# A change to a kernel

A Trainium2 kernel in raw Bass. Each change is traced through the code before it is run; then its result is given, and at the end why.

## The inputs

From the reference program:

~~~python
D_MODEL = 1024
BATCH = 1
SEQ = 256
DEPTH = 2
REL_BUCKETS = 32
REL_MAX_EXACT = 16
REL_MAX_DIST = 128
ATTN_HEADS = 8
GLA_HEADS = 4
GLA_DK = 64
GLA_DV = 128
GLA_RANK = 16
GLA_TAU = 16.0
GLA_CHUNK = 64
SWA_HEADS = ATTN_HEADS
SWA_KV_HEADS = 2
SWA_DH = 64
SWA_WINDOW = 128
MOBA_HEADS = ATTN_HEADS
MOBA_KV_HEADS = 2
MOBA_DH = 128
MOBA_BLOCK = 256
MOBA_TOPK = 3
MOBA_Q_CHUNK = 32
EPS = 1e-6
A_WIDTH = GLA_HEADS * GLA_DV
B_WIDTH = SWA_HEADS * SWA_DH
C_WIDTH = MOBA_HEADS * MOBA_DH
EVEN_WIDTH = A_WIDTH + B_WIDTH
EVEN_SPLITS = (GLA_HEADS * GLA_DK, GLA_HEADS * GLA_DK, A_WIDTH, GLA_RANK, A_WIDTH,
               B_WIDTH, SWA_KV_HEADS * SWA_DH, SWA_KV_HEADS * SWA_DH, B_WIDTH)
EVEN_COLS = 2832
ODD_SPLITS = (C_WIDTH, MOBA_KV_HEADS * MOBA_DH, MOBA_KV_HEADS * MOBA_DH, C_WIDTH)
ODD_COLS = 2560
N_EVEN = (DEPTH + 1) // 2
N_ODD = DEPTH // 2
PLE_DIM = 256
N_EVEN_2 = (DEPTH + 1) // 2
N_ODD_2 = DEPTH // 2
DA_HEADS = 4
DA_HEAD_DIM = 64
ROPE_THETA = 500000.0
def setup_inputs(seed=0):
    out = dict(first_inputs(seed))
    for name, value in second_inputs(seed + 1).items():
        if name != "x":
            out[name + "_2"] = value
    for name, value in third_inputs(seed + 2).items():
        if name != "x":
            out[name + "_3"] = value
    return out
def setup_inputs(seed=0):
    import zlib
    import numpy as np
    out = dict(_drawn_inputs(seed))
    spreads = {}
    factors = {'c_ln_b_2': 2.748,
     'attn_norm_g_3': 2.7,
     'mla_q_norm_g_3': 8.0,
     'mla_kv_norm_g_3': 8.0,
     'ffn_norm_g_3': 4.087,
     'final_norm_g_3': 2.979}
    for name, (base, spread) in spreads.items():
        noise = np.random.default_rng([zlib.crc32(name.encode()), seed]).standard_normal(out[name].shape)
        drawn = base * np.exp(spread * noise) if base else spread * noise
        out[name] = jnp.asarray(drawn.astype(out[name].dtype))
    for name, factor in factors.items():
        out[name] = (out[name] * factor).astype(out[name].dtype)
    return out
~~~

## The kernel

This version passes the check below. Parts that the changes do not touch are left out, as marked.

~~~python
import concourse.bass as bass
from concourse import mybir
F32 = mybir.dt.float32
F32R = mybir.dt.float32r
I32 = mybir.dt.int32
U32 = mybir.dt.uint32
ALU = mybir.AluOpType
ACT = mybir.ActivationFunctionType
AX_X = mybir.AxisListType.X
ENG = mybir.EngineType
ds = bass.ds
P = 128
D = 1024
KT = D // P
SEQ = 256
NT = SEQ // P
# ... lines 17 to 20 left out
RING = 3
# ... lines 22 to 25 left out
NEXP = 8
TOPK3 = 64
NEG = -1.0e30
SLOTS = 128
# ... lines 30 to 32 left out
TWO = (P, P)
THREE = (P, P, META)
N_IN1, N_OUT, N_ODD, N_IN2, N_CIN, N_IN3 = 11, 4, 10, 12, 8, 10
# ... lines 36 to 42 stand in the diff
SPREAD = 1280
SCR = WORK - D
def layout(*fields):
# ... lines 46 to 50 left out
CONSTS, N_CONST = layout(
    ("ident", P), ("tri", P), ("same", P), ("half", 2), ("tril", P), ("causal", P + SEQ),
    ("causal3", P + META + KEYS3), ("cos16", 48), ("sin16", 48), ("cos32", 96), ("sin32", 96), ("experts", NEXP),
    ("upto", P), ("slots", SLOTS), ("tokens", NT))
# ... lines 55 to 60 left out
class Prog:
    def __init__(self, e, step):
        self.e, self.own = e, step
        self.sent, self.passed = {}, {}
        self.chunk = self.again = 0
    def other_way(self):
        other = Prog(self.e, self.own)
        other.sent, other.passed = dict(self.sent), dict(self.passed)
        other.chunk, other.again = self.chunk, AHEAD + MOE_CHUNKS
        return other
    def tell(self, ins, sem):
        ins.then_inc(sem, 1)
        self.sent[sem.num] = self.sent.get(sem.num, 0) + 1
    def told(self, sem):
        return sem, self.sent[sem.num]
    def next(self, sem, by=1):
        self.passed[sem.num] = self.passed.get(sem.num, 0) + by
        return sem, self.passed[sem.num]
    def step(self, ins):
        self.tell(ins, self.own)
    def join(self):
        self.e.wait_ge(*self.told(self.own))
def last_layer(X):
    return 1 + NEXP + (NEXP if X.again else 0)
class Flow:
    def __init__(self, nc, name):
        def sem(what):
            return nc.alloc_semaphore(f"{name}_{what}")
# ... lines 89 to 92 left out
        self.chosen, self.product, self.part_high, self.part_low = (
            sem("chosen"), sem("product_made"), sem("part_high"), sem("part_low"))
        self.weighted, self.w_turned, self.gates_made, self.spread_made, self.kept = (
# ... lines 96 to 105 stand in the diff
    "expert_stored zero_stored rows_stored0 rows_stored1 scale_spread scaled scored small_made small_out soft spatial_done spatial_loaded "
    "spread squared states summed tokens_stored topped turned units_read var_made var_sq weighed wsn_ready x_first x_last "
    "xs_act xs_dve z_made z_scaled").split()
class Kernel:
    def __init__(self, nc, args, out):
# ... lines 111 to 113 left out
        self.ring = buf("ring", [P, RING, CHUNK])
# ... lines 115 to 119 left out
        self.wide = buf("wide", [P, 2, D])
        self.h = buf("h", [P, NT, D])
# ... lines 122 to 124 left out
        self.mix = buf("mix", [P, NT, D])
# ... lines 126 to 131 left out
        self.small = buf("small", [P, 256])
        self.both_gains = self.small[:, 224:240]
        self.ps = nc.alloc_psum_tensor("ps", [P, 8, 512], F32)
# ... lines 135 to 140 stand in the diff
        self.main = Flow(nc, "chunk")
        self.rows_gathered = [nc.alloc_semaphore(f"rows_gathered{u}") for u in range(2)]
        self.s = {name: nc.alloc_semaphore(name) for name in SIGNALS}
        self.steps = {x: nc.alloc_semaphore(f"{x}_steps") for x in ("act", "dve", "pool")}
    def const(self, name, rows=P):
        at, width = CONSTS[name]
        return self.consts[0:rows, at:at + width]
# ... lines 148 to 152 left out
    def row(self, name):
        at, width = ROWS[name]
        return self.rows[:, at:at + width]
    def area(self, at, *shape):
        n = 1
        for x in shape:
            n *= x
        v = self.work[:, at:at + n]
        names = "abcd"[:len(shape)]
        return v if len(shape) == 1 else v.rearrange(f"p ({' '.join(names)}) -> p {' '.join(names)}",
                                                     **dict(zip(names, shape)))
    def tokens(self, lo, width):
# ... lines 165 to 167 left out
    def mix_tile(self, t, rows):
        return self.mix[0:rows, t, :]
def stream_part(k, flow, first, last, offset):
    sp, stream = k.nc.sync, k.a["stream"]
    def load(n, turn):
        for half in range(2):
            if type(turn) is not int or n >= RING:
                sp.wait_ge(flow.split, turn * (2 * RING) + (2 * (n - RING) + half + 1))
            cols = slice(half * HALF, (half + 1) * HALF)
            sp.dma_start(k.ring[:, n % RING, cols], stream[turn * RING + (n + offset), half, :, :]).then_inc(
# ... lines 178 to 184 left out
        with k.nc.Fori(0, turns, engines=(ENG.SP,)) as r:
# ... lines 186 to 190 left out
def split_high(A, k, flow, c, i=0, halves=(0, 1)):
    slot = c % RING
    for half in halves:
        cols = slice(half * HALF, (half + 1) * HALF)
        A.e.wait_ge(flow.landed[slot][half], i * 16 + (c // RING + 1) * 16)
        if half == 0 and (type(i) is not int or c >= RING):
            A.e.wait_ge(flow.used, i * RING + (c + 1 - RING))
        A.e.copy(k.high[:, slot, cols], k.ring[:, slot, cols]).then_inc(flow.high_made, 1)
def split_low(V, k, flow, c, i=0, halves=(0, 1)):
    slot = c % RING
# ... lines 201 to 205 left out
def wait_split(T, flow, c, i=0):
    T.e.wait_ge(flow.split, i * (2 * RING) + (2 * c + 2))
def weights(k, c, lo, n):
    slot = c % RING
    return k.high[:, slot, lo:lo + n], k.low[:, slot, lo:lo + n]
def times(T, out, x, w, start, stop, **more):
    T.e.matmul(out, x[0], w[0], start=start, stop=False, **more)
    T.e.matmul(out, x[0], w[1], start=False, stop=False, **more)
    return T.e.matmul(out, x[1], w[0], start=False, stop=stop, **more)
def split_high_next(A, k, c, halves=(0, 1)):
    if c < k.n_chunks + A.again:
        split_high(A, k, k.main, c, 0, halves)
def split_low_next(V, k, c, halves=(0, 1)):
# ... lines 219 to 221 left out
    step = 2 if sum(tiles) <= 256 else 1
    return [range(k0, min(k0 + step, k_tiles)) for k0 in range(0, k_tiles, step)]
def turn_pe(T, k, src, tiles, k_tiles, freed="parts_low", at=0):
# ... lines 225 to 242 left out
def turn_act(A, k, tiles, k_tiles, high, gain=None, at=0, k0=0):
# ... lines 244 to 251 left out
def turn_dve(V, k, tiles, k_tiles, dst, gain=None, at=0, k0=0):
# ... lines 253 to 265 left out
def newton(V, k, out, var, scratch, done=None):
# ... lines 267 to 291 left out
        ins = T.e.transpose(k.ps[:, 4 + b, (n * NT + t) * P:(n * NT + t + 1) * P], k.h[:, t, kt * P:(kt + 1) * P],
                            k.const("ident"))
    return ins
def turn_pair(T, k, b, turned="turned"):
    turn_columns(T, k, b, 0)
    T.tell(turn_columns(T, k, b, 1), k.s[turned])
def turn_first(T, k, turned="turned"):
    turn_pair(T, k, 0, turned)
    turn_pair(T, k, 1, turned)
def turn_last(T, k, t, turned="turned"):
    for b in (2, 3):
        ins = turn_columns(T, k, b, t)
# ... lines 304 to 306 left out
    turn_dve(V, k, TWO, 4, k.xT, gain, at=4)
# ... lines 308 to 367 left out
        ins = A.e.activation(k.work[:, SCR + t * 512:SCR + (t + 1) * 512], k.h[:, t, cols], ACT.Square,
                             accum_out=squares_of(k, 0)[:, 2 * half + t:2 * half + t + 1])
# ... lines 370 to 382 left out
def deferred_act(A, k, gain, sem, first, last, twice=False, start=False):
    turn_act(A, k, TWO, 4, k.xT[0], gain, at=4)
    if start:
        split_high(A, k, k.main, A.chunk)
    A.e.wait_ge(sem, A.passed.get(sem.num, 0) + first)
# ... lines 388 to 414 left out
def scale_twice_dve(V, k, ahead=None):
# ... lines 416 to 418 left out
        ins = V.e.tensor_tensor(gained[:, t, :], k.h[:, t, :], k.wide[:, 0, :], ALU.mult)
# ... lines 420 to 437 left out
def load_row_act(A, k, name):
    at = WIDE_ROWS.index(name)
    A.e.dma_start(k.wide[:, 0, :], k.a["wide_rows"][:, at * D:(at + 1) * D].to_broadcast([P, D])).then_inc(
# ... lines 441 to 458 left out
    V.tell(V.e.tensor_scalar(meta_of(k), meta_of(k), r, None, ALU.mult), k.s["normed"])
def meta_pe(T, k):
    T.e.wait_ge(*T.next(k.s["normed"]))
    for kt in range(KT):
        ins = T.e.transpose(k.ps[:, 7, kt * META:(kt + 1) * META], meta_of(k)[:, kt * P:(kt + 1) * P],
                            k.const("ident", META)[:, 0:META])
# ... lines 465 to 477 left out
class Round:
    def __init__(self, k, c0, u0, n, i=0):
        par = n % 2
        self.n, self.i, self.e, self.first, self.last = n, i, n // FG, n % FG == 0, n % FG == FG - 1
# ... lines 482 to 489 left out
    def count(self):
# ... lines 491 to 504 left out
def dense_pe(T, k, u):
    high, low = k.xT
    flow, c0 = k.main, T.chunk
    acts = hidden_of(k)[2]
    sem, parts = k.s["added"], k.s["parts_low"]
# ... lines 510 to 515 left out
    def first():
# ... lines 517 to 555 left out
    T.e.wait_ge(*T.next(k.s["diagonal"]))
    for t in range(NT):
        ins = T.e.matmul(k.ps[:, 6, t * P:(t + 1) * P], k.const("tril")[:, P - 1:P].to_broadcast([P, P]),
                         scale_rows(k)[1][:, t, :], start=True, stop=True)
# ... lines 560 to 578 left out
        T.tell(sums(1, t, 0, c, stop=True), k.s["ffn_made"])
    sums(0, 0, 1, c)
    T.tell(sums(1, 0, 1, c, stop=True), k.s["ffn_made"])
    sums(0, 1, 1, c)
    T.e.wait_ge(*T.next(k.s["ffn_added"], 2))
# ... lines 584 to 589 left out
def skip_split(A, k, flow, c, i=0):
    if type(i) is not int or c < k.n_chunks + A.again:
        split_high(A, k, flow, c, i)
def skip_split_low(V, k, flow, c, i=0):
# ... lines 594 to 596 left out
    flow, c0 = k.main, A.chunk
# ... lines 598 to 625 left out
def dense_dve(V, k, u):
    flow, c0 = k.main, V.chunk
    places, sums, (high, low) = hidden_of(k)
    spread, diagonal = scale_rows(k)
# ... lines 630 to 641 left out
        ins = V.e.tensor_scalar(diagonal[:, t, :], k.const("ident"), scale_of(k)[:, t:t + 1], None, ALU.mult)
# ... lines 643 to 712 left out
def heads_made_first(T, k, jobs, n):
    T.e.wait_ge(k.s["heads_v"], jobs.base["heads_v"] + (n + 1) // 2)
    if n > 1:
        T.e.wait_ge(k.s["heads_a"], jobs.base["heads_a"] + n // 2)
# ... lines 717 to 730 left out
            V.tell(V.e.tensor_copy(*job_copy(k, banks, n, jobs[n])), k.s["heads_v"])
# ... lines 732 to 809 left out
        ins = A.e.activation(L, L, ACT.Exp, bias=nmax[:, s, t:t + 1], accum_out=total[:, s, t:t + 1])
    if a.sink is not None:
        ins = A.e.activation(extra[:, s, :], nmax[:, s, :], ACT.Exp, bias=a.sink(s))
# ... lines 813 to 821 left out
    ins = A.e.copy(k.probT[:, h % 2, 0:3, :].rearrange("p b w -> p (b w)"), k.ps[:, bank, at:at + 3 * P])
    if a.meta:
        ins = A.e.copy(k.probM[0:META, h % 2, :, :].rearrange("p b w -> p (b w)"), a.meta_rows(k))
# ... lines 825 to 838 left out
        ins = V.e.tensor_reduce(nmax[:, s, t:t + 1], a.logits_of(k, s, t), AX_X, ALU.max, negate=True)
# ... lines 840 to 844 left out
        ins = V.e.tensor_scalar(nmax[:, s, :], extra[:, s, :], -1.0, None, ALU.mult)
# ... lines 846 to 861 left out
    ins = V.e.tensor_tensor(a.out(h), got, total[:, h, :].unsqueeze(2).to_broadcast([P, NT, a.dv]), ALU.mult)
# ... lines 863 to 865 left out
        ins = V.e.tensor_tensor(a.out(h), a.out(h), a.gate(h), ALU.mult)
# ... lines 867 to 871 left out
def set_up_act(A, k):
# ... lines 873 to 875 left out
    A.e.dma_start(e.down, a["gla_down"]).then_inc(s["down_loaded"], 16)
# ... lines 877 to 899 left out
        ins = T.e.matmul(k.ps[0:8, 6 + kind, 0:BIAS], k.small[0:33, 192:200], bucket[:, kind, 0:BIAS],
                         start=True, stop=True)
    T.tell(ins, k.s["bias_made"])
def bias_vectors_act(A, k):
    A.e.wait_ge(*A.next(k.s["bias_made"]))
# ... lines 905 to 916 left out
def load_bias_act(A, k, kind):
    A.e.wait_ge(k.s[f"rows_stored{kind}"], 16)
    for t in range(NT):
        src = bass.AP(tensor=k.bias_rows.tensor, offset=kind * 8 * BIAS + 255 - t * P,
                      ap=[[2 * 8 * BIAS - 1, P], [BIAS, 8], [1, (t + 1) * P]])
        A.e.dma_start(bias_of(k)[:, :, t * P:(2 * t + 1) * P], src).then_inc(k.s["bias_loaded"], 16)
def chunk_pe(T, k, m, tiles, after=None, within=None, bank=None):
# ... lines 924 to 944 left out
def evac_act(A, k, dst, m, func=None, at=None, r=None, bank=None):
# ... lines 946 to 949 left out
        ins = A.e.activation(dst[:, :, at:at + CW], got, func or ACT.Copy)
# ... lines 951 to 955 left out
def half_pe(T, k, n, part):
    c, t, bank = T.chunk, n % NT, n % 3
    high, low = k.xT
    if part == 0:
        wait_split(T, k.main, c)
        if n >= 3:
            T.e.wait_ge(*T.next(k.s["added"]))
# ... lines 963 to 965 left out
        ins = times(T, k.ps[:, bank, :], x, weights(k, c, kt * 512, 512), kt == 0, kt == 3)
# ... lines 967 to 972 left out
def half_dve(V, k, n):
    t, cols = n % NT, slice(512 * (n // 2 % 2), 512 * (n // 2 % 2 + 1))
    if t == 0:
        V.e.wait_ge(*V.next(k.s["half_made"]))
# ... lines 977 to 979 left out
    V.tell(V.e.tensor_tensor(k.h[:, t, cols], k.h[:, t, cols], k.ps[:, n % 3, :], ALU.add), k.s["added"])
def last_halves_pe(T, k, router=False):
    added = k.s["added"]
# ... lines 983 to 985 left out
    T.e.wait_ge(added, T.passed[added.num] + 2)
# ... lines 987 to 1047 left out
    def out(self, k, h):
        return k.ps[:, 4 + h % 2, h // 2 * SEQ:(h // 2 + 1) * SEQ]
# ... lines 1050 to 1065 left out
def down_pe(T, k, g):
    T.e.wait_ge(*T.next(k.s["down_split"]))
    for kt in range(KT):
        w = tuple(part[:, kt, :] for part in g.down_parts)
        ins = times(T, k.ps[0:16, 2, 0:SEQ], w, (k.xT[0][:, kt, 0:SEQ], k.xT[1][:, kt, 0:SEQ]), kt == 0, kt == KT - 1)
    T.tell(ins, k.s["down_made"])
def gate_pe(T, k, g):
    T.e.wait_ge(*T.next(k.s["down_ready"]))
    for t in range(NT):
        ins = T.e.matmul(k.ps[:, 3, t * 256:(t + 1) * 256], g.downT[:, t * P:(t + 1) * P], g.up, start=True, stop=True)
# ... lines 1076 to 1085 left out
def gla_scores_pe(T, k, g):
    heads_made(T, k)
    T.e.wait_ge(*T.next(k.s["kd_made"]))
# ... lines 1089 to 1115 left out
def even_pe(T, k):
# ... lines 1117 to 1136 left out
    def after5(t):
        if t == 0:
            T.e.wait_ge(*T.next(k.s["cleared"]))
# ... lines 1140 to 1149 left out
    def after10(t):
        if t == 0:
            T.e.wait_ge(*T.next(k.s["copied"]))
            T.e.wait_ge(k.s["evac"], T.passed[k.s["evac"].num] + 1)
            jobs.pe(T, k, range(2))
        if t == 1:
            heads_made_first(T, k, jobs, 2)
            T.e.wait_ge(*T.next(k.s["bias_loaded"], 32))
# ... lines 1158 to 1162 left out
    turn_pe(T, k, k.mix_tile, TWO, 4, at=1)
# ... lines 1164 to 1177 left out
def even_act(A, k):
# ... lines 1179 to 1182 left out
    evac_act(A, k, g.pr, 0, r=r)
    A.e.wait_ge(*A.next(s["down_made"]))
    A.tell(A.e.copy(g.downT, k.ps[0:16, 2, 0:SEQ]), s["down_ready"])
# ... lines 1186 to 1190 left out
    A.step(A.e.activation(g.t1, g.t1, ACT.Exp, scale=-1.0))
    A.join()
    A.tell(A.e.activation(g.t1, g.t1, ACT.Ln, bias=1.0), s["logged"])
    evac_act(A, k, g.pr, 1, r=r)
# ... lines 1195 to 1197 left out
    evac_act(A, k, g.pr, 2, r=r)
# ... lines 1199 to 1201 left out
    A.e.activation(g.t2, g.b, ACT.Exp, scale=-1.0)
# ... lines 1203 to 1205 left out
    A.tell(A.e.activation(g.t3, g.t3, ACT.Exp), s["ends"])
    evac_act(A, k, g.pr, 3, r=r)
# ... lines 1208 to 1210 left out
    evac_act(A, k, g.pr, 4, ACT.Silu, r=r)
    split_high_next(A, k, 7)
    evac_act(A, k, g.pr, 5, ACT.Silu, r=r)
# ... lines 1214 to 1219 stand in the diff
    A.tell(ins, s["copied"])
    split_high_next(A, k, 9)
    evac_act(A, k, g.pr, 7, ACT.Silu, r=r)
# ... lines 1223 to 1225 left out
    evac_act(A, k, g.pr, 8, r=r)
    split_high_next(A, k, 11)
    evac_act(A, k, g.pr, 9, r=r)
    jobs_act(A, k, g.swa_jobs, SWA_BANKS, range(2))
    split_high_next(A, k, 12)
    evac_act(A, k, g.pr, 10, r=r)
    jobs_act(A, k, g.swa_jobs, SWA_BANKS, range(2, 3))
    turn_act(A, k, TWO, 4, k.xT[0], at=1)
# ... lines 1234 to 1244 left out
def even_dve(V, k):
    g, ps, s = Even(k), k.ps, k.s
# ... lines 1247 to 1252 left out
        ins = V.e.scalar_tensor_tensor(g.t2[:, t, :], g.z[:, t, :], scale_of(k)[:, t:t + 1], g.b_up, ALU.mult, ALU.add)
# ... lines 1254 to 1268 left out
    V.e.wait_ge(*V.next(s["ends"]))
    V.tell(V.e.tensor_tensor(g.kd, g.key, g.t3, ALU.mult), s["kd_made"])
# ... lines 1271 to 1273 left out
    V.e.wait_ge(*V.next(s["gla_scored"]))
    V.e.wait_ge(*V.told(s["cleared"]))
    mask = k.const("tri").bitcast(U32).unsqueeze(1).to_broadcast([P, NT, P])
    for h in range(4):
        ins = V.e.copy_predicated(g.attT[:, h], mask, g.out(k, h).rearrange("p (t c) -> p t c", t=NT))
# ... lines 1279 to 1293 left out
    V.e.wait_ge(*V.next(s["copied"]))
# ... lines 1295 to 1302 left out
    V.e.wait_ge(*V.next(s["bias_loaded"], 32))
# ... lines 1304 to 1306 left out
    turn_dve(V, k, TWO, 4, k.xT, at=1)
    V.e.wait_ge(s["evac"], evac + 8)
    V.chunk = 11
# ... lines 1310 to 1335 left out
def odd_pe(T, k):
# ... lines 1337 to 1351 left out
    def after(m, t):
        if t == 0:
            if m == 7:
                T.e.wait_ge(*T.next(k.s["bias_loaded"], 32))
# ... lines 1356 to 1360 left out
        chunk_pe(T, k, m, TWO, lambda t, m=m: after(m, t), lambda m=m: turn_heads(m))
# ... lines 1362 to 1423 left out
def odd_dve(V, k):
# ... lines 1425 to 1433 left out
    V.e.wait_ge(*V.next(k.s["bias_loaded"], 32))
# ... lines 1435 to 1465 left out
def block1_act(A, k):
    deferred_act(A, k, "norm0", k.s["x_first"], 48, 0, start=True)
    A.e.wait_ge(k.s["down_loaded"], 16)
# ... lines 1469 to 1475 left out
def block1_dve(V, k):
# ... lines 1477 to 1481 left out
    V.e.wait_ge(*V.next(k.s["down_high"]))
# ... lines 1483 to 1522 left out
def before_attention_act(A, k):
    A.e.wait_ge(*A.next(k.s["angles_made"]))
# ... lines 1525 to 1594 left out
def mixer_pe(T, k):
# ... lines 1596 to 1614 left out
    def after10(t):
        if t == 1:
            T.e.wait_ge(*T.next(k.s["conv_z"]))
# ... lines 1618 to 1628 left out
    T.e.wait_ge(*T.next(k.s["conv_low"]))
    last_halves_pe(T, k)
def mixer_act(A, k):
# ... lines 1632 to 1660 left out
    A.e.wait_ge(*A.next(k.s["conv_made"]))
# ... lines 1662 to 1666 left out
def mixer_dve(V, k):
# ... lines 1668 to 1677 left out
    V.e.wait_ge(*V.next(k.s["angled"]))
# ... lines 1679 to 1724 left out
    V.e.wait_ge(*V.next(k.s["conv_high"]))
# ... lines 1726 to 1776 left out
def ple_act(A, k, gain, twice=False):
# ... lines 1778 to 1803 left out
    added = A.passed.get(k.s["prod_out"].num, 0)
    A.e.wait_ge(k.s["prod_out"], added + 2)
# ... lines 1806 to 1821 left out
    def out(n):
        cols = slice(n * CW, (n + 1) * CW)
        V.e.wait_ge(k.s["evac"], evac + n + 1)
        if n < 3:
            V.e.wait_ge(*V.next(k.s["prod"]))
        else:
            V.e.wait_ge(k.main.used, c0 + 3)
        V.step(V.e.tensor_tensor(tmp[:, n], k.ps[:, 4 + n, :].rearrange("p (t w) -> p t w", t=NT), gate[:, :, cols],
                                 ALU.mult))
        V.join()
        V.tell(V.e.tensor_tensor(k.h[:, 0:NT, cols], k.h[:, 0:NT, cols], tmp[:, n], ALU.add), k.s["prod_out"])
# ... lines 1833 to 1889 left out
def spatial_act(A, k):
# ... lines 1891 to 1897 left out
    for slot, name in enumerate(("lng", "lnb")):
        at = WIDE_ROWS.index(name)
        A.e.dma_start(k.wide[:, slot, :], k.a["wide_rows"][:, at * D:(at + 1) * D].to_broadcast([P, D])).then_inc(
# ... lines 1901 to 1908 left out
    A.e.wait_ge(*A.next(k.s["centred"]))
# ... lines 1910 to 1929 left out
def spatial_dve(V, k):
    z, wsT, scr, normed_v = spatial_of(k)
    vv = z[:, :, D:2 * D]
# ... lines 1933 to 1940 left out
    V.tell(V.e.tensor_scalar(mu, mu, -1.0 / D, None, ALU.mult), k.s["centred"])
    split_low_next(V, k, c0 + 6)
    V.e.wait_ge(k.s["spatial_loaded"], 64)
    V.e.wait_ge(*V.told(k.s["centred"]))
# ... lines 1945 to 1948 left out
    V.tell(V.e.tensor_scalar(var, var, 1.0 / D, 1e-5, ALU.mult, ALU.add), k.s["var_made"])
    V.step(V.e.tensor_tensor(wsT, wsT, k.const("tril").unsqueeze(1).to_broadcast([P, 8, P]), ALU.mult))
# ... lines 1951 to 1960 left out
    def groups(pair):
        V.e.wait_ge(*V.next(k.s["gated_mm"]))
        V.e.wait_ge(k.s["evac"], evac + 5 + pair)
        for g in (2 * pair, 2 * pair + 1):
            cols = slice(g * P, (g + 1) * P)
            ins = V.e.scalar_tensor_tensor(k.mix[:, :, cols], group_out(k, g).rearrange("p (t c) -> p t c", t=NT),
                                           k.col("bs", g), z[:, :, cols], ALU.add, ALU.mult)
        V.tell(ins, k.s["spatial_done"])
    groups(0)
    groups(1)
    split_low_next(V, k, c0 + 9)
    turn_dve(V, k, TWO, 4, k.xT, at=2)
    groups(2)
# ... lines 1974 to 1990 left out
class Route:
    def __init__(self, k):
        at = [MOE]
        def area(*shape):
            v = k.area(at[0], *shape)
            at[0] += shape[0] * (shape[1] if len(shape) == 2 else 1)
            return v
        self.rw, self.lg, self.top = area(KT, 8), area(NT, 8), area(NT, 8)
        self.idx, self.idf = area(NT, 8).bitcast(U32), area(NT, 8)
# ... lines 2000 to 2006 stand in the diff
    xs = Route(k).xs
    A.e.wait_ge(k.s["heads_turned"], A.next(k.s["heads_turned"], 2)[1] - 1)
# ... lines 2009 to 2013 left out
def router_operand_dve(V, k, half):
    xs = Route(k).xs
    V.e.wait_ge(*V.next(k.s["heads_turned"], 2))
# ... lines 2017 to 2021 left out
def route_pe(T, k):
    r, ps, s = Route(k), k.ps, k.s
# ... lines 2024 to 2029 left out
    T.e.wait_ge(s["added"], T.passed[s["added"].num] - 1)
    turn_last(T, k, 0, "heads_turned")
# ... lines 2032 to 2035 left out
    T.e.wait_ge(s["added"], T.passed[s["added"].num])
    turn_last(T, k, 1, "heads_turned")
# ... lines 2038 to 2040 left out
    T.e.wait_ge(*T.next(s["chosen_made"]))
    T.e.matmul(ps[:, 0, 0:16], k.const("upto"), r.chosen.rearrange("p t e -> p (t e)"), start=True, stop=True)
    T.tell(T.e.matmul(ps[:, 0, 8:16], r.ones, r.chosen[:, 0, :], start=False, stop=True, skip_group_check=True),
# ... lines 2044 to 2046 left out
    T.e.wait_ge(*T.next(s["normed"]))
def route_act(A, k):
# ... lines 2049 to 2051 left out
    A.e.wait_ge(s["added"], A.passed[s["added"].num] + 6)
# ... lines 2053 to 2055 left out
    A.e.wait_ge(*A.next(s["added"], 8))
# ... lines 2057 to 2064 left out
    A.e.wait_ge(*A.next(s["diff"]))
    A.tell(A.e.activation(k.small[:, 212:214], k.small[:, 210:212], ACT.Exp), s["expd"])
    A.e.wait_ge(*A.told(s["expd"]))
    A.e.dma_start(k.token_rows.rearrange("(t p) d -> p t d", p=P), k.mix[:, :, :]).then_inc(s["tokens_stored"], 16)
def route_dve(V, k):
# ... lines 2070 to 2096 left out
    V.e.wait_ge(*V.next(s["counted"]))
# ... lines 2098 to 2103 left out
    V.e.wait_ge(*V.next(s["counted"]))
# ... lines 2105 to 2126 left out
class Moe:
    def __init__(self, k):
        self.sel, self.spread = k.area(1024, NT, P), k.spread
        self.weighted = k.area(4096, NEXP * NT, P)
        self.chosen = self.weighted
        self.index = k.small[:, 192:200].bitcast(U32)
        self.gate = k.small[:, 56:64]
        self.outs = k.proj[:, 0:NEXP * D]
        self.slots = k.const("slots")
    def out(self, e):
        return self.outs[:, e * D:(e + 1) * D]
    def ranked(self, rank, t):
        return self.out(NT * rank + t)
    def rows(self, e):
        return self.out(e).rearrange("p (n w) -> p n w", n=KT)
def slot_tokens(k, u):
    return tuple(part[:, :, u * SLOTS:(u + 1) * SLOTS] for part in k.xT)
# ... lines 2144 to 2151 left out
def rows_round(late):
    return 8 if late else 1
def moe_pe(T, k, flow, c0, u0, read=None):
    m, ps, kept = Moe(k), k.ps, (NEXP - 1 if T.again else 0)
    ident = k.const("ident")
    def gather(bank, n):
        for kt in range(4 * n, 4 * n + 4):
            for t in range(NT):
                ins = T.e.matmul(ps[:, bank, (kt % 4) * P:(kt % 4 + 1) * P], k.mix[:, t, kt * P:(kt + 1) * P],
                                 m.sel[:, t, :], start=(t == 0), stop=(t == NT - 1))
        T.tell(ins, flow.product)
    def turn_weighted(n):
        T.e.wait_ge(*T.next(flow.weighted))
# ... lines 2165 to 2177 stand in the diff
            T.e.wait_ge(*T.next(sem, 16))
        for kt in range(4 * n, 4 * n + 4):
            ins = T.e.transpose(ps[:, bank, (kt % 4) * P:(kt % 4 + 1) * P], k.mix[:, e % 2, kt * P:(kt + 1) * P],
                                ident)
        T.tell(ins, flow.product)
    def up(g, j, turned=None):
# ... lines 2184 to 2186 left out
        for n in range(KT // 2):
            if n == 2 and turned is not None:
                turn(turned)
# ... lines 2190 to 2192 left out
    def turn(g):
        T.e.wait_ge(flow.acted, g.count())
# ... lines 2195 to 2197 left out
    def down(g, c, i, last=False):
        wait_split(T, flow, c, i)
        T.e.wait_ge(flow.act_low, g.count())
# ... lines 2201 to 2203 left out
        for f, half in order:
            ins = times(T, ps[:, 2 * (g.e % 2) + half, :], tuple(part[:, f * P:(f + 1) * P] for part in g.parts),
                        weights(k, c, f * D + half * 512, 512), g.first and f == 0, g.last and f == 1,
                        skip_group_check=True)
            if last and (f, half) == (1, 0):
                T.tell(ins, flow.half_down)
        ins.then_inc(flow.used, 1)
    def beside(e, r):
# ... lines 2212 to 2219 stand in the diff
            turn_weighted(r - 2)
    def beside_sums(e, r):
        if r == rows_round(e == 0 and not T.again) and e < NEXP - 1:
# ... lines 2223 to 2225 left out
    def one(g):
        before = Round(k, c0, u0, g.n - 1, g.i)
        if g.first:
# ... lines 2229 to 2232 left out
        up(g, 1)
        if type(g.i) is int:
# ... lines 2235 to 2241 stand in the diff
        T.e.wait_ge(*T.next(flow.chosen))
        gather(2, 0)
# ... lines 2244 to 2252 left out
    expert_rounds(k, c0, u0, ENG.PE, one, lambda e: (e == 0 and not T.again) or e == NEXP - 1)
    T.e.wait_ge(*T.next(flow.spread_made, 2))
    turn(Round(k, c0, u0, NEXP * FG - 1))
    for e in SUMMED:
        for half in range(2):
            T.e.wait_ge(*T.next(flow.part_low))
            for t in range(NT):
                for n, part in enumerate(out_parts(k, e, half)):
                    ins = T.e.matmul(token_sums(k, half, t), m.spread[:, e, t * P:(t + 1) * P], part,
                                     start=(e == SUMMED[0] and n == 0), stop=(e == SUMMED[1] and n == 1))
                if e == SUMMED[1]:
                    T.tell(ins, flow.product)
        if e == SUMMED[0]:
            down(Round(k, c0, u0, NEXP * FG - 1), c0 + MOE_CHUNKS - 1, 0, last=True)
    return more
def moe_act(A, k, flow, c0, u0, read=None):
    m, ps, more = Moe(k), k.ps, None
    def high(u, bank, n):
        A.e.wait_ge(*A.next(flow.product))
# ... lines 2272 to 2275 left out
    def gates(n):
        A.e.wait_ge(*A.next(flow.w_turned))
        if n > SUMMED[0]:
# ... lines 2279 to 2287 left out
    def parts(g):
        A.e.wait_ge(flow.act_turned, g.count())
# ... lines 2290 to 2292 left out
        A.tell(A.e.copy(m.out(e), ps[:, 2 * (e % 2):2 * (e % 2) + 2, :].rearrange("p b w -> p (b w)")), flow.kept)
    def beside(e, r):
# ... lines 2295 to 2302 stand in the diff
            A.e.wait_ge(*A.told(flow.gates_made))
            for half in range(2):
                rows(SUMMED[0], m.rows(SUMMED[0]), half)
    def beside_sums(e, r):
        if r == rows_round(e == 0 and not A.again) and e < NEXP - 1:
            high((e + 1) % 2, 2 - 2 * (e % 2), 0)
    def one(g):
# ... lines 2310 to 2315 left out
        split_high(A, k, flow, c0 + 3 * g.n + 2, g.i)
        silu(g)
# ... lines 2318 to 2325 stand in the diff
        A.e.wait_ge(*A.next(k.s["routed"]))
        more = read()
# ... lines 2328 to 2330 left out
    expert_rounds(k, c0, u0, ENG.Activation, one, lambda e: (e == 0 and not A.again) or e == NEXP - 1)
# ... lines 2332 to 2334 left out
    rows(SUMMED[1], out_sums(k, SUMMED[1]), 0)
    A.e.wait_ge(flow.used, c0 + MOE_CHUNKS)
    rows(SUMMED[1], out_sums(k, SUMMED[1]), 1)
# ... lines 2338 to 2344 stand in the diff
                                    ALU.is_equal, ALU.mult)
        V.tell(ins, flow.weighted)
# ... lines 2347 to 2362 left out
    def ranks():
        r, experts = Route(k), k.const("experts")
        for rank in range(2):
            for t in range(NT):
                V.step(V.e.scalar_tensor_tensor(r.hot[:, NT * rank + t, :], experts, r.idf[:, t, rank:rank + 1],
                                                place[:, t, 0:NEXP], ALU.is_equal, ALU.mult))
        V.join()
        V.step(V.e.tensor_reduce(r.slot, r.hot, AX_X, ALU.add))
        V.join()
        V.step(V.e.tensor_scalar(r.off, r.slot, SLOTS - 0.5, 4096.0, ALU.is_gt, ALU.mult))
        for rank in range(2):
            cols = slice(NT * rank, NT * (rank + 1))
            V.step(V.e.scalar_tensor_tensor(r.row[:, cols], r.idf[:, :, rank], float(SLOTS), r.slot[:, cols], ALU.mult,
                                            ALU.add))
        V.join()
        V.step(V.e.tensor_scalar(r.slot, r.slot, -0.5, 4096.0, ALU.is_lt, ALU.mult))
        V.step(V.e.tensor_tensor(r.row, r.row, r.off, ALU.add))
# ... lines 2380 to 2388 stand in the diff
        gate = (k.small[:, 214:216], k.small[:, 212:214])[rank]
# ... lines 2390 to 2398 stand in the diff
    def parts(g):
        V.e.wait_ge(flow.act_high, g.count())
        V.e.tensor_tensor(g.parts[1], g.turned, g.parts[0].bitcast(F32), ALU.subtract).then_inc(flow.act_low, 1)
    def beside(e, r):
        late = e == 0 and not V.again
# ... lines 2404 to 2411 stand in the diff
        if e == NEXP - 1 and r - 1 in SUMMED:
            weigh(r - 1)
        if e == NEXP - 1 and r - 3 in SUMMED:
            spread(r - 3)
        if e == NEXP - 1 and r == NEXP + 2:
            rows(SUMMED[0], m.rows(SUMMED[0]))
    def beside_sums(e, r):
        if r == rows_round(e == 0 and not V.again) and e < NEXP - 1:
            low((e + 1) % 2, 2 - 2 * (e % 2), 0)
    def one(g):
# ... lines 2422 to 2426 left out
        activate(g)
        if type(g.i) is int:
# ... lines 2429 to 2435 stand in the diff
        V.e.wait_ge(*V.told(k.s["routed"]))
        more = read()
# ... lines 2438 to 2440 left out
    expert_rounds(k, c0, u0, ENG.DVE, one, lambda e: (e == 0 and not V.again) or e == NEXP - 1)
    parts(Round(k, c0, u0, NEXP * FG - 1))
    split_low(V, k, flow, c0 + MOE_CHUNKS + 1)
    rows(SUMMED[1], out_sums(k, SUMMED[1]))
    return more
def moe_add_dve(V, k, turn):
    for half in range(2):
        cols = slice(half * 512, (half + 1) * 512)
        for t in range(NT):
            V.e.wait_ge(k.main.product, turn * MOE_PRODUCTS + MOE_PRODUCTS - 4 + 2 * half + t + 1)
            V.tell(V.e.tensor_tensor(k.h[:, t, cols], k.h[:, t, cols], token_sums(k, half, t), ALU.add),
                   k.main.moe_added)
def overflow(k, engine):
    return k.nc.values_load(Route(k).more[0:1, 0:1], engines=(engine,), min_val=0, max_val=1)
def moe_again_pe(T, k):
    T.e.wait_ge(*T.next(k.main.moe_added, 4))
    ident = k.const("ident")
# ... lines 2458 to 2461 left out
def moe_again_act(A, k):
    A.e.wait_ge(*A.next(k.main.moe_added, 4))
    A.next(k.main.product, 4)
# ... lines 2465 to 2585 left out
JOB_BANKS, INDEX_JOB_BANKS, INDEX_BANKS, MLA_BANKS, DSA_BANKS = (3, 4, 5), (0, 6), (6, 7), (3, 4, 5), (3, 4)
# ... lines 2587 to 2612 left out
def index_act(A, k, b3, heads):
    for h in heads:
        A.e.wait_ge(*A.next(k.s["idx_made"]))
        if h >= 2:
            A.e.wait_ge(*A.next(k.s["idx_added"]))
        A.tell(A.e.activation(b3.relu[h % 2], k.ps[:, INDEX_BANKS[h % 2], 0:sum(b3.keys)], ACT.Relu,
                              scale=64 ** -0.5), k.s["relu_made"])
def index_dve(V, k, b3, heads):
    for h in heads:
        V.e.wait_ge(*V.next(k.s["relu_made"]))
        if h:
            V.e.wait_ge(*V.told(k.s["idx_added"]))
# ... lines 2625 to 2634 left out
def choose_dve(V, k, b3, s):
    at = (0, b3.keys[0])
    if s == 0:
        V.join()
        V.e.wait_ge(*V.told(k.s["idx_added"]))
# ... lines 2640 to 2714 left out
def block3_pe(T, k):
# ... lines 2716 to 2720 left out
    T.e.wait_ge(*T.next(k.s["normed"]))
# ... lines 2722 to 2728 left out
    T.e.wait_ge(*T.next(k.s["index_roped"]))
    T.e.wait_ge(*T.next(k.s["pool_roped"]))
    index = Jobs(T, k, b3.index_jobs, INDEX_JOB_BANKS)
# ... lines 2732 to 2795 left out
def block3_act(A, k):
# ... lines 2797 to 2841 left out
    def step(s):
        exp_act(A, k, mla, s)
        spread_act(A, k, mla, s)
# ... lines 2845 to 2885 left out
    A.e.wait_ge(*A.next(k.s["ffn_added"], 2))
    A.step(square_act(A, k, 0))
    preload(A, k, ACT.Sqrt)
    A.e.wait_ge(*A.next(k.s["ffn_added"], 2))
# ... lines 2890 to 2898 left out
def block3_dve(V, k):
# ... lines 2900 to 2962 left out
    for half in range(2):
# ... lines 2964 to 2966 left out
        V.e.wait_ge(*V.told(k.s["ffn_added"]))
        for t in range(NT):
            V.step(V.e.tensor_tensor(gained[:, t, cols], k.h[:, t, cols], k.wide[:, 0, cols], ALU.mult))
    r = scale_h_dve(V, k)
# ... lines 2971 to 3010 stand in the diff
    gathers_pool(G, k, 0)
    with k.nc.If(more > 0):
        G.e.wait_ge(k.main.moe_added, 4)
        gathers_pool(G, k, 1)
def block3_pool(G, k):
# ... lines 3016 to 3019 left out
    G.e.wait_ge(k.s["experts_left"], 1)
# ... lines 3021 to 3079 left out
        moe_again_dve(over, k)
        after_experts_dve(over, k)
        block3_dve(over, k)
# ... lines 3083 to 3088 stand in the diff
def sync_program(k):
    sp, part = k.nc.sync, k.moe_at + MOE_CHUNKS + AHEAD
    set_up_sync(k)
# ... lines 3092 to 3111 left out
def shape_constants():
# ... lines 3113 to 3120 left out
    put("tokens", i[:, None] + P * np.arange(NT)[None, :])
# ... lines 3122 to 3151 left out
def weight_stream(w):
# ... lines 3153 to 3196 left out
    def third(a, ukv, uq):
        first = np.concatenate([a[:, 256:416], a[:, 2464:2536], np.zeros((D, 24), a.dtype), a[:, 0:256]], axis=1)
# ... lines 3199 to 3266 left out
~~~

## The check

Each version is built for the chip and then run in the instruction-level simulator with its race detector on. The run must end, and the outputs must be finite and agree with the reference within bounds. A version can fail by a data race, a semaphore race, a deadlock, NaN or inf, wrong values, a read of memory that it has not written, or a refusal by the build. The simulator fills memory that was never written with NaN and refuses most reads of bytes that still belong to an earlier tile. The race detector takes semaphore waits and drains, with what follows from them, as order. Queue order serves between TensorE's matmuls and transposes, except in the row-tile case below; on another engine it does not order a compute instruction's write after an earlier compute instruction's read, whatever the distance. It also counts as data races, when nothing orders them, two engines on one PSUM bank and 32-partition quadrant, reads included; two matmuls from different row tiles of one tiling mode into one bank and quadrant; and two Pool instructions in which different Q7 cores both read or both write the same 16 partitions, the cores being counted from each operand's start partition. A wait on an engine's compute instruction covers its earlier compute instructions. Most reads of SBUF or PSUM bytes last written under another tensor's name are refused, padding included.

## Change 1, to the kernel above

~~~diff
--- before.py
+++ after.py
@@ -36,7 +36,7 @@
 FFN_CHUNKS = 3 * FG
 MOE_CHUNKS = NEXP * FFN_CHUNKS
 SUMMED = (NEXP - 2, NEXP - 1)
-MOE_PRODUCTS = 2 + 1 + 2 * (NEXP - 1) + 4
+MOE_PRODUCTS = 2 + 2 * (NEXP - 1) + 4
 WORK = 9216
 SWI = 0
 MOE = 3328
@@ -96,10 +96,10 @@
             sem("weighted"), sem("weighted_turned"), sem("gates_made"), sem("spread_made"), sem("expert_kept"))
         self.moe_added, self.half_down = sem("moe_added"), sem("half_down")
 SIGNALS = (
-    "added all_chosen angled angles_made bias_loaded bias_made centred chosen_made cleared conv_high conv_low "
-    "conv_made conv_z copied counted diagonal diff experts_left down_high down_loaded down_made down_ready down_split ends "
+    "added angled angles_made bias_loaded bias_made centred chosen_made cleared conv_high conv_low "
+    "conv_made conv_z copied counted scattered tokens_back diagonal diff experts_left down_high down_loaded down_made down_ready down_split ends "
     "evac expd exped exps ffn_added ffn_made final_done final_loaded gained gated gated_mm gla_done gla_made "
-    "gla_scored half_made heads_a heads_turned heads_v idx_added idx_made index_roped indices_made kd_made "
+    "gla_scored half_made heads_a heads_turned heads_v idx_added idx_made index_roped kd_made "
     "ke_made kept ki_copied ki_turned kr_copied kr_turned kv_added left line_stored logged masked masked_l "
     "meta_parts meta_turned mixed meta_cleared mla_roped normed ones_set out_stored outed p_loaded params parts_high parts_low "
     "plain pool_roped probs_turned prod prod_out qk_roped ranked rank_rows reduced relu_made root route_made routed router_loaded "
@@ -135,6 +135,7 @@
         self.bias_line = nc.dram_tensor("bias_line", [2, 8 * BIAS], F32).ap()
         self.bias_rows = nc.dram_tensor("bias_rows", [P, 2 * 8 * BIAS], F32).ap()
         self.token_rows = nc.dram_tensor("token_rows", [SEQ, D], F32).ap()
+        self.slot_rows = nc.dram_tensor("slot_rows", [NEXP * SLOTS + 1, D], F32).ap()
         self.expert_rows = nc.dram_tensor("expert_rows", [SUMMED[0] * SLOTS + 1, D], F32).ap()
         self.n_chunks = args["stream"].shape[0]
         self.moe_at = N_IN1 + 2 * N_OUT + N_ODD + N_IN2 + FFN_CHUNKS + 3 * N_OUT + 1 + N_CIN
@@ -1214,6 +1215,7 @@
     split_high_next(A, k, 8)
     evac_act(A, k, g.pr, 6, ACT.Silu, r=r)
     A.e.wait_ge(*A.next(s["gla_made"]))
+    A.e.wait_ge(s["zero_stored"], 48)
     for b in range(2):
         ins = A.e.copy(k.mix[:, :, 0:512].rearrange("p t (h u e) -> p t h u e", h=2, u=2)[:, :, :, b, :],
                        k.ps[:, 4 + b, :].rearrange("p (h t e) -> p t h e", h=2, t=NT))
@@ -2000,7 +2002,7 @@
         self.gates, self.place, self.place2, self.chosen = area(NT, 8), area(NT, 9), area(NT, 9), area(NT, 8)
         self.pick, self.most, self.ones = area(NT, 8), area(2), area(P)
         self.hot, self.slot, self.off, self.row = area(2 * NT, 8), area(2 * NT), area(2 * NT), area(2 * NT)
-        self.row_index = area(2 * NT).bitcast(U32)
+        self.row_index, self.slot_index = area(2 * NT).bitcast(U32), area(2 * NT).bitcast(U32)
         self.more = self.most[:, 1:2].bitcast(I32)
         self.xs = k.proj[:, 0:KT * SEQ].rearrange("p (k s) -> p k s", k=KT)
 def router_operand_act(A, k, half):
@@ -2165,13 +2167,6 @@
         for t in range(NT):
             ins = T.e.transpose(ps[:, n % 2, t * P:(t + 1) * P], m.weighted[:, NT * n + t, :], ident)
         T.tell(ins, flow.w_turned)
-    def indices(first):
-        T.e.wait_ge(*T.next(k.s["all_chosen"]))
-        for e in range(first, NEXP):
-            for t in range(NT):
-                ins = T.e.matmul(ps[:, 3, e:e + 1], m.chosen[:, e * NT + t, :], k.const("tokens")[:, t:t + 1],
-                                 start=(t == 0), stop=(t == NT - 1))
-        T.tell(ins, flow.product)
     def turn_rows(e, bank, n):
         if n == 0:
             sem = k.rows_gathered[e % 2]
@@ -2212,8 +2207,6 @@
         late = e == 0 and not T.again
         if r == rows_round(late) + 1 and e < NEXP - 1:
             turn_rows(e + 1, 3 - 2 * (e % 2), 1)
-        if late and r == 1:
-            indices(1)
         if e == NEXP - 1 and r - 2 in SUMMED:
             if r - 2 == SUMMED[0]:
                 T.e.wait_ge(flow.kept, kept + e)
@@ -2235,7 +2228,6 @@
             beside_sums(g.e, g.n % FG)
         down(before, g.down, g.i)
     if T.again:
-        indices(0)
         turn_rows(0, 2, 0)
         turn_rows(0, 3, 1)
     else:
@@ -2295,8 +2287,6 @@
         late = e == 0 and not A.again
         if r == rows_round(late) + 1 and e < NEXP - 1:
             high((e + 1) % 2, 3 - 2 * (e % 2), 1)
-        if late and r == 1:
-            A.next(flow.product)
         if e == NEXP - 1 and r - 2 in SUMMED:
             gates(r - 2)
         if e == NEXP - 1 and r == NEXP + 2:
@@ -2318,8 +2308,6 @@
         if type(g.i) is int:
             beside_sums(g.e, g.n % FG)
         split_high(A, k, flow, c0 + 3 * g.n + 3, g.i)
-    if A.again:
-        A.next(flow.product)
     high(0, 2, 0)
     high(0, 3, 1)
     if read is not None:
@@ -2338,7 +2326,6 @@
     return more
 def moe_dve(V, k, flow, c0, u0, gates, place, read=None):
     m, ps, more = Moe(k), k.ps, None
-    product = MOE_PRODUCTS if V.again else 0
     def weigh(n):
         for t in range(NT):
             ins = V.e.tensor_scalar(m.weighted[:, n * NT + t, :], m.slots, place[:, t, n:n + 1], gates[:, t, n:n + 1],
@@ -2380,9 +2367,11 @@
         V.join()
         V.step(V.e.tensor_tensor(r.row, r.row, r.slot, ALU.add))
         V.join()
-        V.step(V.e.tensor_scalar(r.row, r.row, float(SUMMED[0] * SLOTS), None, ALU.min))
+        V.step(V.e.tensor_scalar(r.off, r.row, float(NEXP * SLOTS), None, ALU.min))
+        V.step(V.e.tensor_scalar(r.slot, r.row, float(SUMMED[0] * SLOTS), None, ALU.min))
         V.join()
-        V.tell(V.e.tensor_copy(r.row_index, r.row), k.s["ranked"])
+        V.step(V.e.tensor_copy(r.slot_index, r.off))
+        V.tell(V.e.tensor_copy(r.row_index, r.slot), k.s["ranked"])
     def add(rank, t):
         if (rank, t) == (0, 0):
             V.e.wait_ge(*V.next(k.s["rank_rows"], 16 * 2 * NT))
@@ -2390,9 +2379,6 @@
         V.step(V.e.scalar_tensor_tensor(k.h[:, t, :], m.ranked(rank, t), gate[:, t:t + 1], k.h[:, t, :], ALU.mult,
                                         ALU.add))
         V.join()
-    def indices(count, first):
-        V.e.wait_ge(flow.product, product + count)
-        V.tell(V.e.tensor_copy(m.index[:, first:NEXP], ps[:, 3, first:NEXP]), k.s["indices_made"])
     def activate(g):
         V.e.wait_ge(flow.silu, g.count())
         V.e.tensor_tensor(g.act, g.hidden[:, 1, :], g.silu, ALU.mult).then_inc(flow.acted, 1)
@@ -2404,8 +2390,6 @@
         if r == rows_round(late) + 1 and e < NEXP - 1:
             low((e + 1) % 2, 3 - 2 * (e % 2), 1)
         if late and r == 1:
-            indices(3, 1)
-        if e == 1 and r == 0:
             ranks()
         if e == NEXP - 1 and 3 <= r < 3 + 2 * NT:
             add(*divmod(r - 3, NT))
@@ -2429,7 +2413,7 @@
             beside_sums(g.e, g.n % FG)
         split_low(V, k, flow, c0 + 3 * g.n + 3, g.i)
     if V.again:
-        indices(1, 0)
+        ranks()
     low(0, 2, 0)
     low(0, 3, 1)
     if read is not None:
@@ -2971,40 +2955,47 @@
     V.e.wait_ge(*V.told(k.s["scaled"]))
     V.tell(V.e.tensor_scalar(k.h[:, 0, :], gained[:, 0, :], r[:, 0:1], None, ALU.mult), k.s["final_done"])
 def gathers_pool(G, k, turn):
-    m, flow, r = Moe(k), k.main, Route(k)
-    place, first = (r.place, r.place2)[turn], 1 - turn
-    for e in range(first, NEXP):
-        for t in range(NT):
-            ins = G.e.tensor_scalar(m.chosen[:, e * NT + t, :], m.slots, place[:, t, e:e + 1], None, ALU.is_equal)
-    G.tell(ins, k.s["all_chosen"])
-    G.e.wait_ge(k.s["tokens_stored"], 16)
-    G.e.wait_ge(*G.next(k.s["indices_made"]))
-    if turn == 0:
-        zero = m.out(NEXP - 1)[0:1, :]
-        G.step(G.e.memset(zero, 0.0))
-        G.join()
-        G.e.dma_start(k.expert_rows[SUMMED[0] * SLOTS:SUMMED[0] * SLOTS + 1, :], zero).then_inc(k.s["zero_stored"], 16)
+    m, flow, r, first = Moe(k), k.main, Route(k), 1 - turn
+    product = turn * MOE_PRODUCTS
     def store(e):
         G.e.wait_ge(flow.kept, turn * (NEXP - 1) + e + 1)
         G.e.dma_start(k.expert_rows[e * SLOTS:(e + 1) * SLOTS, :], m.out(e)).then_inc(k.s["expert_stored"], 16)
+    if turn:
+        G.e.wait_ge(k.s["tokens_stored"], 16)
+        G.e.dma_start(k.mix[:, :, :], k.token_rows.rearrange("(t p) d -> p t d", p=P)).then_inc(k.s["tokens_back"], 16)
+        G.e.wait_ge(k.s["tokens_back"], 16)
+    else:
+        G.e.wait_ge(k.s["normed"], 2)
+    G.e.wait_ge(*G.next(k.s["ranked"]))
+    G.e.wait_ge(k.s["zero_stored"], 48)
+    for n in range(2 * NT):
+        G.e.indirect_dma_start(k.slot_rows, bass.IndirectOffsetOnAxis(ap=r.slot_index[:, n:n + 1], axis=0),
+                               k.mix[:, n % NT, :], None).then_inc(k.s["scattered"], 16)
+    G.e.wait_ge(k.s["scattered"], (turn + 1) * 16 * 2 * NT)
     for e in range(first, NEXP):
         if e >= 4:
             store(e - 4)
         if e >= first + 2:
-            G.e.wait_ge(flow.product, turn * MOE_PRODUCTS + 3 + 2 * (e - 2))
-        G.e.indirect_dma_start(k.mix[:, e % 2, :], None, k.token_rows,
-                               bass.IndirectOffsetOnAxis(ap=m.index[:, e:e + 1], axis=0)).then_inc(
-                                   k.rows_gathered[e % 2], 16)
+            G.e.wait_ge(flow.product, product + 2 + 2 * (e - 2))
+        elif not turn:
+            G.e.wait_ge(flow.product, 2)
+        G.e.dma_start(k.mix[:, e % 2, :], k.slot_rows[e * SLOTS:(e + 1) * SLOTS, :]).then_inc(k.rows_gathered[e % 2], 16)
     for e in range(NEXP - 4, SUMMED[0]):
         store(e)
-    G.e.wait_ge(*G.next(k.s["ranked"]))
-    G.e.wait_ge(k.s["zero_stored"], 16)
     G.e.wait_ge(k.s["expert_stored"], (turn + 1) * 16 * SUMMED[0])
     for n in range(2 * NT):
         G.e.wait_ge(flow.used, k.moe_at + turn * (AHEAD + MOE_CHUNKS) + 3 * (FG * SUMMED[0] + 3 + 2 * n))
         G.e.indirect_dma_start(m.ranked(*divmod(n, NT)), None, k.expert_rows,
                                bass.IndirectOffsetOnAxis(ap=r.row_index[:, n:n + 1], axis=0)).then_inc(
                                    k.s["rank_rows"], 16)
+def clear_rows_pool(G, k):
+    zero = k.mix[:, 1, :]
+    G.step(G.e.memset(zero, 0.0))
+    G.join()
+    for e in SUMMED:
+        G.e.dma_start(k.slot_rows[e * SLOTS:(e + 1) * SLOTS, :], zero).then_inc(k.s["zero_stored"], 16)
+    G.e.dma_start(k.expert_rows[SUMMED[0] * SLOTS:SUMMED[0] * SLOTS + 1, :], zero[0:1, :]).then_inc(
+        k.s["zero_stored"], 16)
 def experts_pool(G, k):
     G.e.wait_ge(*G.next(k.s["routed"]))
     more = overflow(k, ENG.Pool)
@@ -3083,6 +3074,7 @@
 def gpsimd_program(k):
     G = Prog(k.nc.gpsimd, k.steps["pool"])
     angles_pool(G, k)
+    clear_rows_pool(G, k)
     experts_pool(G, k)
     block3_pool(G, k)
     G.e.wait_ge(k.s["out_stored"], 32)
~~~

### Trace

**Step 1. The hunks.**
- `MOE_PRODUCTS` goes from 2+1+14+4 = 21 to 2+14+4 = 20.
- `SIGNALS` drops `all_chosen` and `indices_made`, and gains `scattered` and `tokens_back`.
- `slot_rows`, a DRAM tensor of 1025 rows by 1024, is new.
- `even_act` waits `zero_stored` 48 before the GLA copies into `k.mix`.
- `Route` gains `slot_index`, four more columns.
- `moe_pe`, `moe_act` and `moe_dve` lose the index matmuls (bank 3) and their counts. `ranks()` moves to e = 0, r = 1, and also runs in the second turn.
- `ranks` now makes two clamped indices.
- `gathers_pool` scatters `k.mix` into `slot_rows`, then loads slot rows back plainly. Its `tokens_stored` wait stands under `if turn`.
- `clear_rows_pool` is new and runs after `angles_pool`.

**Step 2. Do the product counts still agree?** First turn: PE tells `flow.product` at `gather(2, 0)` and the second gather, giving 2. Experts 1 to 7 add two each in `turn_rows`, giving 16, and the closing sums add 4, giving 20. Second turn: `turn_rows(0, 2, 0)` and `turn_rows(0, 3, 1)` give 2, then 14 and 4, again 20. On ACT the two `A.next(flow.product)` calls that skipped the index product are gone together with that product. `moe_add_dve` waits `MOE_PRODUCTS - 4 + 2 * half + t + 1`, which is 17 to 20 in the first turn. The counts agree.

**Step 3. Pool's waits before each load.** In turn 0, `first` = 1. For e = 1, `elif not turn` waits product 2, so both gathers have read `k.mix`. For e = 2, product + 2 + 0 = 2, the same fact, with half 0 as destination. For e = 3 it is 4, after expert 1's two `turn_rows` have read half 1. For e = 7 it is 12, after expert 5. In turn 1, e = 0 and 1 follow `scattered` 128, and e = 2 waits 22, after expert 0 is turned. PE's reads are covered.

**Step 4. `ranks` by hand.** After the last addition `r.row` is e·128 + slot, raised by 4096 or more for a rank outside this turn's slots. `r.off` becomes min(row, 1024) and `r.slot` becomes min(row, 768). Both old contents were consumed before the preceding `V.join()`. A further join stands before the two copies. `V.tell(..., k.s["ranked"])` is on the second copy, and a wait on an engine's compute instruction covers its earlier compute instructions, so `slot_index` is covered. Index 1024 is the last of 1025 rows, in bounds.

**Step 5. Does `slot_index` collide in `work`?** From the printed areas, `MOE` is 3328. The printed fields add 128 + 214 + 52 = 394 columns, to 3722, with `m.weighted` at 4096. Fields in the left-out lines are not visible, but the growth is only 4 columns.

**Step 6. `clear_rows_pool`.** The memset fills `k.mix[:, 1, :]`, and `G.step` with `G.join` orders it before three DMAs, each adding 16 to `zero_stored`. Every reader of that semaphore waits for the full 48, so no partial count is used. ACT's wait precedes its copies into `k.mix`, and DVE passes `copied` before the later lines of `even_dve`. The lines of `angles_pool` are left out, so its waits cannot be followed.

**Step 7. What in turn 0 orders the accesses to `k.mix`?** Three kinds exist. ACT's writes are meant to be covered by `G.e.wait_ge(k.s["normed"], 2)`; the tells to `normed` are partly left out, so the constant cannot be confirmed. PE's reads are covered as in step 3. The third is in `route_act`: `A.e.dma_start(k.token_rows.rearrange(...), k.mix[:, :, :]).then_inc(s["tokens_stored"], 16)`. That DMA reads both halves of `k.mix`.

Before the change, Pool executed `G.e.wait_ge(k.s["tokens_stored"], 16)` in each turn before the first gather into `k.mix[:, e % 2, :]`. That one wait covered two hazards: the gather's read of `token_rows`, and its overwrite of the store's source. The new code has:

`if turn: G.e.wait_ge(k.s["tokens_stored"], 16)`

With turn = 0 it is skipped. Pool then waits `normed` 2, `ranked`, `zero_stored` 48, `scattered` 64 and product 2, and issues `G.e.dma_start(k.mix[:, 1, :], k.slot_rows[128:256, :])`.

**Step 8. Can one of those waits imply that the store has finished?** `normed` reaches 2 on ACT, and `ranked` comes from DVE. `product` comes from PE, whose gathers read `k.mix` and also need `flow.chosen`. `scattered` counts Pool's own DMAs, and `zero_stored` belongs to DMAs finished long before.

At best such a chain can show that ACT issued the store. It cannot show that the DMA finished reading its source. The Trainium skill's DMA page says nothing orders DMAs across the 16 engines, and that the ordering an author has is the completion semaphore at its full increment. The store's semaphore is `tokens_stored`, and its only other printed use is the second-turn wait. The store on the ACT queue and the load on the Pool queue are therefore unordered on half 1 (e = 1) and half 0 (e = 2): a read and a write of the same SBUF bytes.

**Step 9. Are the four scatters ordered among themselves?** They are issued in a row, with only the total of 64 waited afterwards. Ranks within an expert's capacity go to distinct rows. Overflowing ranks all go to row 1024, and in turn 1 so does every rank outside the second set of slots. Several DMAs can then write row 1024 with no wait between them. The row's content is never loaded, since loads stop at row 1023, yet the writes overlap. Whether this occurs depends on routing, so it is a possible second race.

**Step 10. Unfilled slots.** `clear_rows_pool` zeroes slot rows only for `SUMMED` = (6, 7). For experts 1 to 5 in turn 0, `slot_rows[e * SLOTS:(e + 1) * SLOTS, :]` is loaded whole, and 512 assignments over 1024 slots leave many rows unwritten, so NaN from never-written DRAM is loaded. Slots become columns after the transposes and partitions of `out(e)` after `down`, and the final gather picks only filled rows or row 768. Data flow keeps these NaN out of the sum if a transpose passes values through. It is still a read of rows that the kernel never wrote, at the same load as the race.

**Step 11. Weighing.** The counts, indices and clearing semaphores hold as printed. The missing first-turn wait on `tokens_stored` is met on every run, because turn 0 always executes and the store and the load name the same bytes. The shared overflow row is a second fault of the same kind that depends on the data. The unwritten slot rows are the main rival and would show as a refused read or NaN. The forecast is a data race on `k.mix` between the token store and the first slot-row load.

Verdict before the run: it fails with a data race (chance of passing: 6 in 100).

### Result

The version failed with a data race.

~~~text
RaceCondition: Single-core race (core 0)
WRITE(mix) without proper synchronization with prior op READ(mix) that updates tokens_stored to 16, but this WRITE only waited on tokens_stored >= 0. Both are SDMA packets (numbered per (queue, engine) ring, over the whole run, in the order their producers registered them): prior is packets on HWDGE queue of Activation (qActDynamicHW) engines 0,1,2,3,4,5,6,7,8,9,10,11,12,13,14,15 (#25 on engine 0); current is packets on SWDGE queue 0 (qPoolDynamic) engines 0,1,2,3,4,5,6,7,8,9,10,11,12,13,14,15 (#7 on engine 0): different DMA queues, and nothing but a waited semaphore orders packets across queu [cut]
Prior Instruction I-13966 : ACT DMACopy wait:S[expd]>=1 out=[dt.float32@token_rows_set:[[1024, 128], [131072, 2], [1, 1024]]] in=[dt.float32@mix_set:[[2048, 128], [1024, 2], [1, 1024]]] queue=qActDynamicHW mode=Copy oob_is_err=True cce_op=AluOpType.bypass single_packet=False ant_dge_precooked=True  update:S[tokens_stored]+=16
Current Instruction I-22738 :  PL DMACopy wait:S[chunk_product_made]>=2 out=[dt.float32@mix_set+1024:[[2048, 128], [1, 1024]]] in=[dt.float32@slot_rows_set+131072:[[1024, 128], [1, 1024]]] queue=qPoolDynamic mode=Copy oob_is_err=True cce_op=AluOpType.bypass single_packet=False ant_dge_precooked=False  update:S[rows_gathered1]+=16
~~~

## Trying a fix

Step 7 found this fault. The prior READ(mix), I-13966, is the ACT store adding 16 to `tokens_stored`; the current WRITE, I-22738, is Pool's e = 1 load (`rows_gathered1`), waiting product 2 but `tokens_stored` 0. The repair must supply that wait in turn 0, so it moves above `if turn:`.

~~~diff
--- before.py
+++ after.py
@@ -2961,6 +2961,6 @@
         G.e.wait_ge(flow.kept, turn * (NEXP - 1) + e + 1)
         G.e.dma_start(k.expert_rows[e * SLOTS:(e + 1) * SLOTS, :], m.out(e)).then_inc(k.s["expert_stored"], 16)
+    G.e.wait_ge(k.s["tokens_stored"], 16)
     if turn:
-        G.e.wait_ge(k.s["tokens_stored"], 16)
         G.e.dma_start(k.mix[:, :, :], k.token_rows.rearrange("(t p) d -> p t d", p=P)).then_inc(k.s["tokens_back"], 16)
         G.e.wait_ge(k.s["tokens_back"], 16)
~~~

The full 16 of `tokens_stored` now stands before every slot-row load, e = 1 and e = 2 alike, so the store has finished reading both halves. ACT issues the store after `expd`, with no printed dependence on Pool's gathers, so a deadlock is unlikely. No count or space changes. The main risk is hidden behind the race: slot rows of experts 1 to 5 that no rank fills are loaded unwritten, and their NaN may be refused or spread. Chance of passing: 64 in 100.

The patched version produced NaN or inf.

~~~text
NonfiniteError: slot_rows has 48128 nan elements, 36.71875%
~~~

### A second try, on top of the first

The first fault is gone: no race is reported, and the NaN it hid now shows, which step 11 named as the rival. 36.71875% of 131072 elements is 48128, or 47 rows of 1024. So one 128-row load from `slot_rows` met 47 unwritten rows, likely the e = 1 load. The scatters write only rows that ranks name, while Pool loads all 128 rows of an expert, and `for e in SUMMED:` clears only experts 6 and 7. Turn 0 loads experts 1 to 7, and turn 1 also expert 0. A repair must give every loadable row a value before the scatters, so the clearing loop covers `range(NEXP)`. Nine DMAs then add 9 · 16 = 144, so both printed waits for 48 must become 144.

~~~diff
--- before.py
+++ after.py
@@ -1216,5 +1216,5 @@
     evac_act(A, k, g.pr, 6, ACT.Silu, r=r)
     A.e.wait_ge(*A.next(s["gla_made"]))
-    A.e.wait_ge(s["zero_stored"], 48)
+    A.e.wait_ge(s["zero_stored"], 144)
     for b in range(2):
         ins = A.e.copy(k.mix[:, :, 0:512].rearrange("p t (h u e) -> p t h u e", h=2, u=2)[:, :, :, b, :],
@@ -2968,5 +2968,5 @@
         G.e.wait_ge(k.s["normed"], 2)
     G.e.wait_ge(*G.next(k.s["ranked"]))
-    G.e.wait_ge(k.s["zero_stored"], 48)
+    G.e.wait_ge(k.s["zero_stored"], 144)
     for n in range(2 * NT):
         G.e.indirect_dma_start(k.slot_rows, bass.IndirectOffsetOnAxis(ap=r.slot_index[:, n:n + 1], axis=0),
@@ -2993,5 +2993,5 @@
     G.step(G.e.memset(zero, 0.0))
     G.join()
-    for e in SUMMED:
+    for e in range(NEXP):
         G.e.dma_start(k.slot_rows[e * SLOTS:(e + 1) * SLOTS, :], zero).then_inc(k.s["zero_stored"], 16)
     G.e.dma_start(k.expert_rows[SUMMED[0] * SLOTS:SUMMED[0] * SLOTS + 1, :], zero[0:1, :]).then_inc(
~~~

All 1024 loadable rows are zeroed, and the full 144 precedes both the scatters and ACT's overwrite of the zero source, so loads find zeros or scattered tokens. Row 1024 stays uncleared but is never loaded. Turn 1 finds finite leftovers in unfilled rows. The new risk is the count of 144, which a wait in a left-out line could contradict. A further hidden fault in later loads, the rank gathers or the second turn weighs more. Chance of passing: 80 in 100.

The patched version passed the check.

The pass confirms both mends: the first-turn `tokens_stored` wait removed the race, and clearing all eight experts' rows removed the NaN. The patched version was not run on a chip. The patch cures both faults and keeps the scatter scheme. It gives up overlap of the first-turn scatters with the token store; in the first turn the wait could also stand just before the slot-row loads.

## Why change 1 failed

The deciding rule is that only a waited semaphore at its full increment orders DMAs on different queues, as the message says and the Trainium skill's DMA page confirms. Before the change, the `tokens_stored` wait in every turn also protected the store's source, not only the gather's read of `token_rows`.

The runs showed a second fault. A plain load of a whole block reads every row of it, so under this check each row needs a value beforehand, even one whose result no later gather picks. The runs do not show whether the unwritten rows of experts 1 to 5 would change any output on a chip; for them the clearing may only satisfy the check. The old gather read only `token_rows`, which the store writes in full; `slot_rows` is filled row by row.

By the DMA page the overlap is real on a chip: `token_rows` could receive expert 1's rows. In the printed lines only the second turn's `tokens_back` load reads them, so outputs would suffer only when that turn runs.

The trace in hindsight. Steps 7 and 8 decided it: they found the skipped first-turn wait, and the message names exactly that store and that load. One detail of step 3 is false: in turn 0 `first` is 1, so `if e >= first + 2` begins at e = 3, and e = 2 takes `elif not turn` like e = 1. The value waited, product 2, is the same, so its conclusion stands. Step 7's count of three kinds of access is also false: Pool's own scatters read `k.mix` too, and the wait for `scattered` 64 covers them before the loads.

The recounts hold: 20 products, `scattered` 64 and 128, 394 `Route` columns, and 48 for the three clearing DMAs of the failing version. Step 7's `normed` constant and step 6's `angles_pool` rested on left-out lines; the patched version keeps both as they were and passed.

Step 10's unwritten rows were the second fault: experts 1 to 5 hold 640 rows against at most 512 assignments. The check refused the NaN in `slot_rows`, so whether the data flow would have kept it out of the sum was not tested. Step 9's shared row 1024 remains in the patched version.

To carry over. When a wait before a DMA is dropped or made conditional, check whether the wait also guarded the earlier DMA's source buffer against the next load, in each turn of the loop. When a plain load of whole blocks takes the gather's place, check also that every row it reads has been written.
